# A change to a kernel

A Trainium2 kernel in raw Bass. Each change is traced through the code before it is run; then its result is given, and at the end why.

## The inputs

From the reference program:

~~~python
D_MODEL = 1024
BATCH = 1
SEQ = 512
DEPTH = 1
CONV_WIDTH = D_MODEL // 2
CONV_KERNEL = 31
N_HEADS = 8
HEAD_DIM = 64
ATT_WIDTH = N_HEADS * HEAD_DIM
N_BRANCH = 2
D_FF = -(-8 * D_MODEL // (3 * 256)) * 256
IN_COLS = 2 * CONV_WIDTH + 3 * ATT_WIDTH + N_BRANCH * D_MODEL
Q_BLOCK = 128
EPS = 1e-6
RET_HEADS = 8
RET_HEAD_DIM = 64
RET_WIDTH = RET_HEADS * RET_HEAD_DIM
RET_CHUNK = 128
MLA_HEADS = 8
MLA_NOPE_DIM = 64
MLA_ROPE_DIM = 32
MLA_V_DIM = 64
MLA_Q_RANK = 256
MLA_KV_RANK = 128
MLA_WIDTH = MLA_HEADS * MLA_V_DIM
MIX_WIDTH = RET_WIDTH + MLA_WIDTH
IN_WIDTH = 4 * RET_WIDTH + MLA_Q_RANK + MLA_KV_RANK + MLA_ROPE_DIM
D_FF_2 = 2816
CONV_WIDTH_2 = 3
ROPE_BASE = 10000.0
_drawn_inputs = setup_inputs
def setup_inputs(seed=0):
    out = dict(first_inputs(seed))
    for name, value in second_inputs(seed + 1).items():
        if name != "x":
            out[name + "_2"] = value
    return out
def setup_inputs(seed=0):
    import zlib
    import numpy as np
    out = dict(_drawn_inputs(seed))
    spreads = {}
    factors = {'pre_mix_g': 3.869,
     'post_mix_g': 3.693,
     'pre_ffn_g': 3.872,
     'post_ffn_g': 5.016,
     'conv_b': 4.258,
     'conv_ln_g': 6.907,
     'conv_ln_b': 7.653,
     'attn_norm_w_2': 3.933,
     'ret_gn_w_2': 8.0,
     'mla_q_norm_w_2': 8.0,
     'mla_kv_norm_w_2': 8.0,
     'ffn_norm_w_2': 13.995,
     'conv_b_2': 27.351,
     'final_norm_w_2': 8.355}
    for name, (base, spread) in spreads.items():
        noise = np.random.default_rng([zlib.crc32(name.encode()), seed]).standard_normal(out[name].shape)
        drawn = base * np.exp(spread * noise) if base else spread * noise
        out[name] = __import__('jax').numpy.asarray(drawn.astype(out[name].dtype))
    for name, factor in factors.items():
        out[name] = (out[name] * factor).astype(out[name].dtype)
    return out
~~~

## The kernel

This version passes the check below. Parts that the changes do not touch are left out, as marked.

~~~python
from contextlib import ExitStack
import numpy as np
import concourse.bass as bass
from concourse import mybir
F32 = mybir.dt.float32
F32R = mybir.dt.float32r
I32 = mybir.dt.int32
ACT = mybir.ActivationFunctionType
ALU = mybir.AluOpType
AX = mybir.AxisListType
P = 128
S = 512
D = 1024
DC = D // P
FF = 2816
FC = FF // P
HEADS = 8
PAIRS = HEADS // 2
HD = 64
QB = S // P
EPS = 1e-6
MLA_SCALE = (64 + 32) ** -0.5
NEG = -1e30
TAPS = 32
PAD = TAPS - 1
STAGES = [
    ("glu", 4, 8), ("qk", 4, 8), ("val", 2, 8), ("gate", 8, 8),
    ("att_out", 4, 4), ("conv_out", 4, 4), ("mix_out", 4, 8),
    ("ffn_in0", 8, 8), ("ffn_out0", 4, 8), ("ffn_in1", 8, 8), ("ffn_out1", 4, 8), ("ffn_in2", 6, 8), ("ffn_out2", 4, 6),
    ("ret_qk", 4, 8), ("ret_val", 2, 8), ("latent", 2, 8), ("ret_gate", 2, 8),
    ("up_v", 2, 1), ("up_q", 4, 2), ("up_k", 2, 1), ("mix_out2", 4, 8),
    ("up0", 8, 8), ("down0", 4, 8), ("up1", 8, 8), ("down1", 4, 8), ("up2", 6, 8), ("down2", 4, 6),
]
FFN_PARTS = [8, 8, 6]
# ... lines 35 to 42 stand in the diff
           ("ffn_norm_w_2", DC), ("conv_w_2", 3 * 2 * FC), ("conv_b_2", 2 * FC), ("final_norm_w_2", DC)]
VEC, N_VEC = {}, 0
for _name, _n in VECTORS:
    VEC[_name] = N_VEC
    N_VEC += _n
MATS = ["ident", "tri", "ones_neg", "mask_kq", "mask_qk", "ones", "block_mean"]
SMALL = {"eps": 0, "freq_ret": 1, "sign_ret": 2, "freq_mla": 3, "sign_mla": 4, "log_gamma": 5}
N_SMALL = 16
BLOCK_AT = [0, 512, 1024, 896]
BLOCK_W = [S - kb * P for kb in range(QB)]
ZW = 1280
ROW_AT = [896, 1024, 512, 0]
ROW_W = [(t + 1) * P for t in range(QB)]
HALVES = [(0, 512), (512, ZW)]
NORMS = {}
_q = 0
for _e, (_name, _n) in enumerate([("pre_mix", 8), ("conv_ln", 4), ("post_mix", 8), ("pre_ffn", 8), ("post_ffn", 8),
                                  ("attn2", 8), ("c_kv", 1), ("c_q", 2), ("ffn2", 8), ("final", 8)]):
    NORMS[_name] = (_e, _q, _n)
    _q += _n
ADDED_NORMS = ["pre_mix", "conv_ln", "post_mix", "post_ffn", "ffn2", "final"]
MADE = {"pre_mix": 0, "conv": 8, "pre_ffn": 12, "attn2": 20, "lat": 28, "gn": 31, "ffn2": 35}
MAGIC = 1.5 * 2.0 ** 23
TWO_PI = [6.28125, float(np.float32(0.0019350051879882812)), 2 * np.pi - 6.28125 - float(np.float32(0.0019350051879882812))]
# ... lines 67 to 79 left out
def positive(v):
    return not isinstance(v, int) or v > 0
def build(nc, dram, out):
    st = plan()
    off = [16512]
    def fixed(name, shape, dt=F32):
        size = int(np.prod(shape[1:])) * 4
        t = nc.alloc_sbuf_tensor_at(name, shape, dt, offset=off[0])
        off[0] += (size + 31) // 32 * 32
        return t
    x = fixed("x", [P, DC, S])
    h_hi, h_lo = (fixed(f"h_{p}", [P, DC, S], F32R) for p in ("hi", "lo"))
    raw = [fixed(f"raw{s}", [P, 8, 256]) for s in range(2)]
    w_hi = [fixed(f"w_hi{s}", [P, 8, 256], F32R) for s in range(2)]
    w_lo = [fixed(f"w_lo{s}", [P, 8, 256], F32R) for s in range(2)]
    vec, small = fixed("vec", [P, N_VEC]), fixed("small", [P, N_SMALL])
    mod, gain, c_act = fixed("mod", [P, 6 * DC]), fixed("gain", [P, 4, DC]), fixed("c_act", [P, DC])
    spare = fixed("spare", [P, 2])
    row_stat = fixed("row_stat", [P, 2, 16])
    rounded = fixed("rounded", [P, 5, P], F32R)
    ident, ones, block_mean = fixed("ident", [P, P]), fixed("ones", [P, P]), fixed("block_mean", [P, P])
    ident_r, tri_r, ones_neg_r, mask_kq_r, mask_qk_r = (rounded[:, k, :] for k in range(5))
    BASE = off[0]
    ROOM = 229344 - BASE
    def at(name, kb, shape, dt=F32):
        size = int(np.prod(shape[1:])) * 4
# ... lines 106 to 112 stand in the diff
    ada_acc = [at(f"ada_acc_{s}", 29 + s / 2, [P, P]) for s in range(2)]
    conv_tmp = at("conv_tmp", 30, [P, S])
    gates = at("gates", 32, [P, 2 * DC, S])
    u = at("u", 64, [P, 4, PAD + S])
    conv3 = at("conv3", 72.5, [P, S])
    stage_hi = at("stage_hi", 74.5, [P, 3, S], F32R)
    stage_lo = at("stage_lo", 80.5, [P, 3, S], F32R)
    t_hi, t_lo = at("t_hi", 86.5, [P, ZW], F32R), at("t_lo", 91.5, [P, ZW], F32R)
    ada_raw = [at(f"ada_raw{s}", 96.5 + 4 * s, [P, 8, P]) for s in range(2)]
    glu_sig = [at(f"glu_sig{s}", 92.5 + 2 * s, [P, S]) for s in range(2)]
    sq = [at(f"sq{s}", 74.5 + 2 * s, [P, S]) for s in range(2)]
    sq_sum = at("sq_sum", 78.5, [P, S])
    rs = at("rs", 80.5, [P, S])
    t_n = [at(f"t_n{s}", 82.5 + 2 * s, [P, S]) for s in range(2)]
    h_f = [at(f"h_f{s}", 86.5 + 2 * s, [P, S]) for s in range(2)]
    mean, ln_ms = at("mean", 90.5, [P, S]), at("ln_ms", 92.5, [P, S])
    mid_hi, mid_lo = at("mid_hi", 0, [P, DC, S], F32R), at("mid_lo", 16, [P, DC, S], F32R)
    y = at("y", 32, [P, DC, S])
    act_a = [at(f"act_a{s}", 48 + 2 * s, [P, S]) for s in range(2)]
    act_b = [at(f"act_b{s}", 52 + 2 * s, [P, S]) for s in range(2)]
    act_p = [at(f"act_p{s}", 56 + 2 * s, [P, S]) for s in range(2)]
    cos_ret, sin_ret, cos_mla, sin_mla = (at(n, 61 + 2 * k, [P, S]) for k, n in
                                          enumerate(["cos_ret", "sin_ret", "cos_mla", "sin_mla"]))
# ... lines 136 to 153 left out
    names = """in_const in_mats in_round in_vec in_x0 in_x1 in_lag in_pos ada_f0 ada_f1 ada_f2 ada_f3 ada_f4 ada_f5 ada_f6 ada_f7 ada_a0 ada_a1 raw_full0 raw_full1
        rounded c_act ada0_prod ada0_tree shift0_sum ada0_step scale0_sum mod0_cols mod0_done gain_first pads gain_done
        w_hi_done w_lo_done tile_done group_free
# ... lines 157 to 168 left out
    with ExitStack() as ctx:
        sem = {n: ctx.enter_context(nc.semaphore(n)) for n in names}
        psum = ctx.enter_context(nc.psum_tensor("psum", [P, 8 * S], F32))
        bank = [psum[:, b * S:(b + 1) * S] for b in range(8)]
# ... lines 173 to 176 left out
        raw_full = [sem["raw_full0"], sem["raw_full1"]]
        ada_full = [sem["ada_a0"], sem["ada_a1"]]
        block = ctx.enter_context(nc.Block())
        def col(name, k=0, n=1):
            return vec[:, bass.ds(VEC[name] + k, n)]
        def scol(name, k=0):
            return small[:, bass.ds(SMALL[name] + k, 1)]
        def rstds(name):
            return NORMS[name][0] + (PAIRS if name in ("ffn2", "final") else 0)
        def chunk(t, k, rows=slice(0, P)):
            return t[rows, bass.ds(k, 1), :].rearrange("p a n -> p (a n)")
        def pair_v(t):
            return t.rearrange("p (b n) -> p b n", b=QB)
        @block.sync
        def _(sp):
            sp.dma_start(small[:, :], dram["small"]).then_inc(sem["in_const"], 16)
            sp.dma_start(vec[:, :], dram["vec"]).then_inc(sem["in_vec"], 16)
            def load(stage, k, slot):
                g = stage.g0 + k
                if positive(g - 1):
                    sp.wait_ge(sem["w_lo_done"], g - 1)
                sp.dma_start(raw[slot][:, 0:stage.kc, :].rearrange("p k n -> p (k n)"),
                             dram["w_" + stage.name][bass.ds(k, 1)].rearrange("g p n -> p (g n)")).then_inc(raw_full[slot], 16)
# ... lines 200 to 207 stand in the diff
                def body(i):
                    for s in range(2):
                        load(stage, 2 * i + s, s)
                        for r in range(per):
                            load_ada(ada + (2 * i + s) * per + r, r if per > 1 else s)
                with sp.Fori(0, stage.n // 2) as i:
                    body(i)
            def load_first(*chunks):
                for c in chunks:
                    for half in range(2):
                        sp.dma_start(ada_first[:, 2 * c + half], dram["ada"][half * DC + c]).then_inc(sem[f"ada_f{c}"], 16)
            for t, k in ((ident, 0), (ones, 5), (block_mean, 6)):
                sp.dma_start(t[:, :], dram["mats"][:, k, :]).then_inc(sem["in_mats"], 16)
            load_first(0, 1, 2, 3)
            for half in range(2):
                part = slice(half * DC // 2, (half + 1) * DC // 2)
                sp.dma_start(x[:, part, :], dram["x"][:, part, :]).then_inc(sem[f"in_x{half}"], 16)
# ... lines 225 to 232 stand in the diff
                load(st["glu"], k, k % 2)
                load_ada(k, k % 2)
            stage_loads(st["qk"], 4, 2)
            stage_loads(st["val"], 12, 2)
            stage_loads(st["gate"], 16, 2)
            stage_loads(st["att_out"])
            stage_loads(st["conv_out"])
            stage_loads(st["mix_out"])
            stage_loads(st["ffn_in0"])
            sp.wait_ge(sem["made_lo"], MADE["attn2"])
            sp.dma_start(pos_i[:, :], dram["positions"].to_broadcast([P, S])).then_inc(sem["in_pos"], 16)
            for name in ["ffn_out0", "ffn_in1", "ffn_out1", "ffn_in2", "ffn_out2"]:
                stage_loads(st[name])
            sp.wait_ge(sem["mid_lo_done"], 8 + FC)
            sp.dma_start(lag[:, :], dram["lag"]).then_inc(sem["in_lag"], 16)
            for name in ["ret_qk", "ret_val", "latent", "ret_gate", "up_v", "up_q", "up_k", "mix_out2",
                         "up0", "down0", "up1", "down1", "up2", "down2"]:
                stage_loads(st[name])
            for k in range(DC):
                sp.wait_ge(sem["fin_done"], k + 1)
                sp.dma_start(out[:, k], y[:, k]).then_inc(sem["out_done"], 16)
            sp.wait_ge(sem["out_done"], 16 * DC)
        @block.tensor
        def _(pe):
# ... lines 257 to 272 left out
            def tile(stage, slot, t, x_hi, x_lo, k0=0, rows=False, ready=None, passes=range(PASSES)):
                ps, kc = bank[2 * slot + t], stage.kc
                for r in range(2 if rows else 1):
                    for n in passes:
                        w, xv = ((w_hi, x_hi), (w_lo, x_hi), (w_hi, x_lo))[n]
# ... lines 278 to 289 left out
            def first_group(stage, x_hi, x_lo, k0, ready):
                for k in range(stage.kc):
                    if k >= ready[2]:
                        pe.wait_ge(sem[ready[0]], ready[1] + k - ready[2] + 1)
                    for t in range(2):
                        for n, (w, xv) in enumerate(((w_hi, x_hi), (w_lo, x_hi), (w_hi, x_lo))):
# ... lines 296 to 299 left out
            def weights(g):
                pe.wait_ge(sem["w_lo_done"], g + 1)
# ... lines 302 to 318 left out
                if ready:
                    group(begin, 0, True)
                    group(begin, 1)
                    begin += 1
                if begin < end:
                    with pe.Fori(begin, end) as i:
                        group(i, 0)
                        group(i, 1)
            def scores(zz, q_rows, k_rows, q_at, k_at, hi, lo, start_mask):
                for kb in range(QB):
                    a, w = BLOCK_AT[kb], BLOCK_W[kb]
                    for n, (kk, qq) in enumerate(((hi, hi), (hi, lo), (lo, hi))):
                        last = mm(zz[:, a:a + w], kk[k_rows, k_at, kb * P:(kb + 1) * P], qq[q_rows, q_at, kb * P:S],
                                  start=(n == 0 and kb < 3), stop=(n == 2), skip_group_check=True)
                    if start_mask:
                        last = mm(zz[:, a:a + P], ident_r, mask_kq_r, start=False, stop=True, skip_group_check=True)
                return last
            def values(o, vs_hi, vs_lo, v_at, p_hi, p_lo):
                for kb in range(QB):
                    a, w = BLOCK_AT[kb], BLOCK_W[kb]
                    for n, (vv, aa) in enumerate(((vs_hi, p_hi), (vs_hi, p_lo), (vs_lo, p_hi))):
                        last = mm(o[:, kb * P:S], vv[:, v_at, kb * P:(kb + 1) * P], aa[:, a:a + w],
                                  start=(n == 0 and kb == 0), stop=(n == 2 and kb == QB - 1), skip_group_check=True)
# ... lines 342 to 349 stand in the diff
                if c in SCALE_SUMS:
                    pe.wait_ge(sem["scale0_sum"], SCALE_SUMS.index(c) + 1)
                if c in SHIFT_SUMS:
                    pe.wait_ge(sem["shift0_sum"], SHIFT_SUMS.index(c) + 1)
                for at_col, tile_at, parts in ((DC + c, 2 * c + 1, 2 if c in SCALE_SUMS else DC), (c, 2 * c, 1 if c in SHIFT_SUMS else DC)):
                    for k in range(parts):
                        last = mm(mod_ps[:, at_col:at_col + 1], ada_first[:, tile_at, k, :], c_act[:, k:k + 1] if parts == DC else ones[:, 0:1],
                                  start=(k == 0), stop=(k == parts - 1))
                last.then_inc(sem["mod0_cols"], 1)
            def first_products(g, k):
                if k == 0:
                    weights(g)
                if g == 0:
                    pe.wait_ge(sem["made_lo"], MADE["pre_mix"] + k + 1)
                for t in range(2):
                    for n, (w, xv) in enumerate(((w_hi, h_hi), (w_lo, h_hi), (w_hi, h_lo))):
                        last = mm(bank[2 * g + t], w[g][:, k, t * P:(t + 1) * P], xv[:, k, :],
                                  start=(n == 0 and k == 0), stop=(n == 2 and k == DC - 1))
                    if k == DC - 1:
                        last.then_inc(sem["tile_done"], 1)
            for c in range(4):
                first_columns(c)
            stat_sum("pre_mix")
            first_products(0, 0)
            first_columns(4)
            for k in range(1, 4):
                first_products(0, k)
            first_columns(5)
            first_products(0, 4)
            first_products(1, 0)
            first_columns(6)
            first_products(1, 1)
            first_products(0, 5)
            first_products(1, 2)
            first_columns(7)
            first_products(1, 3)
            first_products(0, 6)
# ... lines 387 to 393 stand in the diff
            gemm(st["qk"], h_hi, h_lo, ada=4, per=2)
            gemm(st["val"], h_hi, h_lo, rows=True, ada=12, per=2)
            def head(i, s):
                rows, n = slice(HD * s, HD * s + HD), 2 * i + s
                for r in range(2):
                    mod_column(16 + n * 2 + r, r)
                if s == 0:
                    pe.wait_ge(sem["qk_lo"], 2 * i + 2)
                scores(z, rows, rows, 0, 1, stage_hi, stage_lo, True).then_inc(sem["z_done"], 1)
                weights(st["gate"].g0 + n)
                tile(st["gate"], s, 0, h_hi, h_lo)
                tile(st["gate"], s, 1, h_hi, h_lo, passes=range(1))
                pe.wait_ge(sem["spl_done"], 2 * n + 2)
                for kb in range(QB):
                    a, w = BLOCK_AT[kb], BLOCK_W[kb]
                    for part in (t_hi, t_lo):
                        last = mm(z[:, a:a + w], tri_r, part[:, a:a + w], start=False, stop=True, skip_group_check=True)
                        for later in range(kb + 1, QB):
                            a2, w2 = BLOCK_AT[later], BLOCK_W[later]
                            last = mm(z[:, a + w - w2:a + w], ones_neg_r, part[:, a2:a2 + w2], start=False, stop=True,
                                      skip_group_check=True)
                last.then_inc(sem["cum_done"], 1)
                tile(st["gate"], s, 1, h_hi, h_lo, passes=range(1, PASSES))
# ... lines 417 to 529 left out
        def _(act):
# ... lines 531 to 535 left out
            def split_hi(stage, k, slot, half):
                g = stage.g0 + k
                act.wait_ge(raw_full[slot], 16 * (stage.g0 // 2 + half + 1))
                if positive(g - 1):
                    act.wait_ge(sem["tile_done"], 2 * g - 2)
                A(w_hi[slot][:, 0:stage.kc, :], raw[slot][:, 0:stage.kc, :], ACT.Copy).then_inc(sem["w_hi_done"], 1)
            def run(stage, evac):
                def step(i, s, final=False):
                    def ahead():
                        if not (final and s):
                            split_hi(stage, 2 * i + s + 1, 1 - s, i + s)
                        elif stage.next:
                            split_hi(stage.next, 0, 0, 0)
# ... lines 549 to 554 left out
                elif n > 2:
# ... lines 556 to 591 left out
                if func is not None:
                    if m >= 2:
                        act.wait_ge(sem["made_lo"], m - 1)
                    A(h_f[m % 2][:, :], src[:, :], func, bias=shift).then_inc(sem["hf_done"], 1)
                    hf[0] += 1
                    act.wait_ge(sem["hf_done"], hf[0])
                    src, shift = h_f[m % 2], None
                if shift is None:
                    A(dst, src[:, :], ACT.Copy).then_inc(sem["made_hi"], 1)
                else:
                    A(dst, src[:, :], ACT.Identity, bias=shift).then_inc(sem["made_hi"], 1)
            act.wait_ge(sem["in_vec"], 16)
            A(c_act[:, :], col("c", 0, DC), ACT.Silu).then_inc(sem["c_act"], 1)
            act.wait_ge(sem["c_act"], 1)
            def first_products(c):
                act.wait_ge(sem[f"ada_f{c}"], 32)
                for k in range(DC):
                    part = ada_first[:, 2 * c, k, :]
                    last = A(part, part, ACT.Copy, scale=c_act[:, k:k + 1])
                last.then_inc(sem["ada0_prod"], 1)
            nc.scalar.preload_act_table_set("natural_log_exp_and_others")
            for c in SHIFT_SUMS[:3]:
                first_products(c)
# ... lines 615 to 629 stand in the diff
            def glu(i, s, k, ahead):
                if k == 0:
                    split_hi(st["glu"], 2, 0, 1)
                elif k > 1:
                    ahead()
                arrived(st["glu"], k, 1)
                if positive(k - 1):
                    act.wait_ge(sem["group_free"], k - 1)
                A(glu_sig[s][:, :], bank[2 * s + 1], ACT.Sigmoid).then_inc(sem["sig_done"], 1)
            def qk(i, s, k, ahead):
                ahead()
                arrived(st["qk"], k, 0)
                A(qkT[:, 2 * k, :], bank[2 * s], ACT.Copy)
                arrived(st["qk"], k, 1)
                free(st["qk"], k, lambda: A(qkT[:, 2 * k + 1, :], bank[2 * s + 1], ACT.Copy))
            def rows_of(stage, dst):
                def evac(i, s, k, ahead):
                    ahead()
                    cols = slice(256 * k, 256 * k + 256)
                    arrived(stage, k, 0)
                    A(dst[:, 0:2, cols], bank[2 * s].rearrange("p (b n) -> p b n", b=2), ACT.Copy)
                    arrived(stage, k, 1)
                    free(stage, k, lambda: A(dst[:, 2:4, cols], bank[2 * s + 1].rearrange("p (b n) -> p b n", b=2), ACT.Copy))
                return evac
            run(st["glu"], glu)
# ... lines 655 to 698 left out
            def att_out(i, s, k, ahead):
# ... lines 700 to 704 left out
                elif k == 1:
                    squares("conv_ln", lambda c: (u[:, c, PAD:PAD + S], conv_tmp[:, :], conv3[:, :])[max(0, c - 1)],
                            lambda c: act.wait_ge(sem["xc_done"], c + 1))
                elif k == 2:
                    norm_rstd("conv_ln", 4 * P)
                else:
                    for c in range(4):
                        made(MADE["conv"] + c, h_hi[:, c, :], col("conv_ln_b", c), ACT.Silu)
# ... lines 713 to 749 left out
            for c in range(DC):
                made(MADE["pre_ffn"] + c, h_hi[:, c, :], mod[:, 3 * DC + c:3 * DC + c + 1])
# ... lines 752 to 787 left out
            def ret_pair(stage, i0, beside):
                def evac(_, slot, k, ahead):
                    i = i0 + k
                    for s in range(2):
# ... lines 792 to 796 left out
                        elif i < PAIRS - 1:
# ... lines 798 to 919 left out
            def conv_gated(stage, part):
                def evac(i, s, k, ahead):
# ... lines 922 to 925 left out
                    for t, buf in ((0, act_a[s]), (1, act_b[s])):
                        arrived(stage, k, t)
                        A(buf[:, :], bank[2 * s + t], ACT.Identity, scale=col("conv_w_2", 2 * 2 * FC + t * FC + chan),
                          bias=col("conv_b_2", t * FC + chan)).then_inc(sem["ident_done"], 1)
# ... lines 930 to 941 left out
        def _(dve):
            tt, ts, stt = nc.vector.tensor_tensor, nc.vector.tensor_scalar, nc.vector.scalar_tensor_tensor
            taps = [0]
            def less(out_lo, full, high):
                return tt(out_lo, full, high.bitcast(F32), ALU.subtract)
            def split_lo(stage, k, slot):
                dve.wait_ge(sem["w_hi_done"], stage.g0 + k + 1)
                less(w_lo[slot][:, 0:stage.kc, :], raw[slot][:, 0:stage.kc, :], w_hi[slot][:, 0:stage.kc, :]
                     ).then_inc(sem["w_lo_done"], 1)
            def run(stage, evac):
                def step(i, s, final=False):
                    def ahead():
                        if not (final and s):
                            split_lo(stage, 2 * i + s + 1, 1 - s)
                        elif stage.next:
                            split_lo(stage.next, 0, 0)
# ... lines 958 to 963 left out
                elif n > 2:
# ... lines 965 to 977 left out
            def normalised(m, src, g):
                stt(t_n[m % 2][:, :], src, g, rs[:, :], ALU.mult, ALU.mult).then_inc(sem["tn_done"], 1)
            def made(m0, n, src, g, dst_hi, dst_lo, shift=None, silu=False, before=None):
                for c in range(n + 1):
                    if c < n:
                        if before:
                            before(c)
                        if c >= 2:
                            dve.wait_ge(sem["made_lo"], m0 + c - 1)
                        normalised(m0 + c, src(c), g(c))
                    if c:
                        m = m0 + c - 1
                        dve.wait_ge(sem["made_hi"], m + 1)
                        full = (h_f if silu else t_n)[m % 2]
                        if shift:
                            last = stt(dst_lo[:, c - 1, :], full[:, :], shift(c - 1), dst_hi[:, c - 1, :].bitcast(F32), ALU.add, ALU.subtract)
                        else:
                            last = less(dst_lo[:, c - 1, :], full[:, :], dst_hi[:, c - 1, :])
                        last.then_inc(sem["made_lo"], 1)
            nc.vector.memset(u[:, :, 0:PAD], 0.0).then_inc(sem["pads"], 1)
            dve.wait_ge(sem["in_vec"], 16)
            dve.wait_ge(sem["c_act"], 1)
            def scale_sums(c):
                dve.wait_ge(sem[f"ada_f{c}"], 32)
                for k in range(DC):
                    part, acc = ada_first[:, 2 * c + 1, k, :], ada_first[:, 2 * c + 1, k % 2, :]
                    if k < 2:
                        last = ts(acc, part, c_act[:, k:k + 1], None, ALU.mult)
                    else:
# ... lines 1007 to 1042 stand in the diff
                if k == 0:
                    split_lo(st["glu"], 2, 0)
                elif k > 1:
                    ahead()
                dve.wait_ge(sem["sig_done"], k + 1)
                arrived(st["glu"], k, 0)
                free(st["glu"], k, lambda: tt(u[:, k, PAD:PAD + S], glu_sig[s][:, :], bank[2 * s], ALU.mult))
            sums = [conv_tmp, conv3]
            def conv_start(pair):
                for a in range(2):
                    c = 2 * pair + a
                    if taps[0] > a:
                        dve.wait_ge(sem["tap"], taps[0] - 1 + a)
                    ts(sums[a][:, :], u[:, c, 0:S], col("conv_w", c * TAPS), col("conv_b", c), ALU.mult, ALU.add).then_inc(sem["tap"], 1)
                taps[0] += 2
            def conv_tap(pair, j, before, last=False):
                for a in range(2):
                    c = 2 * pair + a
                    dve.wait_ge(sem["tap"], before - 1 + a)
                    stt(u[:, c, PAD:PAD + S] if last else sums[a][:, :], u[:, c, bass.ds(j, S)], col("conv_w", c * TAPS + j),
                        sums[a][:, :], ALU.mult, ALU.add).then_inc(sem["tap"], 1)
            def conv_beside(first):
                def evac(i, s, k, ahead):
                    ahead()
# ... lines 1067 to 1073 left out
            run(st["glu"], glu)
# ... lines 1075 to 1078 left out
            def stage_qk(i, before, q, k):
                dve.wait_ge(sem["qk_hi"], 2 * before + 2 * i + 1)
                stt(stage_lo[:, 0, :], chunk(q, i), HD ** -0.5, stage_hi[:, 0, :].bitcast(F32), ALU.mult, ALU.subtract
# ... lines 1082 to 1119 left out
            for c in range(4):
                tt(convolved(c), convolved(c), mean[:, :], ALU.subtract).then_inc(sem["xc_done"], 1)
            def gate_att(i, s, k, ahead):
                if k < 3:
                    ahead()
                else:
                    dve.wait_ge(sem["xc_done"], 4)
                    dve.wait_ge(sem["rs_done"], 2)
                    made(MADE["conv"], 4, convolved, lambda c: col("conv_ln_g", c), h_hi, h_lo, silu=True)
# ... lines 1129 to 1131 left out
                tt(gates[:, DC + 2 * k, :], gates[:, DC + 2 * k, :], bank[2 * s], ALU.mult)
                arrived(st["att_out"], k, 1)
                free(st["att_out"], k, lambda: tt(gates[:, DC + 2 * k + 1, :], gates[:, DC + 2 * k + 1, :], bank[2 * s + 1], ALU.mult))
            run(st["att_out"], gate_att)
            dve.wait_ge(sem["mod_cols"], ADA_REST)
            tt(mod[:, 2 * DC:], mod_ps[:, 2 * DC:], col("ada_b", 2 * DC, 4 * DC), ALU.add).then_inc(sem["mod_done"], 1)
            dve.wait_ge(sem["mod_done"], 1)
            tt(gain[:, 1, :], mod[:, 2 * DC:3 * DC], col("post_mix_g", 0, DC), ALU.mult).then_inc(sem["gain_done"], 1)
            stt(gain[:, 2, :], mod[:, 4 * DC:5 * DC], 1.0, col("pre_ffn_g", 0, DC), ALU.add, ALU.mult).then_inc(sem["gain_done"], 1)
            tt(gain[:, 3, :], mod[:, 5 * DC:6 * DC], col("post_ffn_g", 0, DC), ALU.mult).then_inc(sem["gain_done"], 1)
            def merged(i, s, k, ahead):
                ahead()
                dve.wait_ge(sem["gate_sig"], 2)
                for t in range(2):
                    n = 2 * k + t
                    arrived(st["conv_out"], k, t)
                    gate = lambda: tt(gates[:, n, :], gates[:, n, :], bank[2 * s + t], ALU.mult)
# ... lines 1149 to 1154 left out
                    tt(gates[:, n, :], gates[:, n, :], gates[:, DC + n, :], ALU.add).then_inc(sem["mid_f"], 1)
# ... lines 1156 to 1159 left out
            def add_normed(first, g):
                for c in range(DC + 1):
                    if c < DC:
                        if c >= 2:
                            dve.wait_ge(sem["x_odd" if c % 2 else "x_even"], first // 2 + c // 2)
                        stt(t_n[c % 2][:, :], y[:, c, :], gain[:, g, c:c + 1], rs[:, :], ALU.mult, ALU.mult).then_inc(sem["upd_step"], 1)
                    if c % 2:
                        dve.wait_ge(sem["upd_step"], first + c)
                        tt(x[:, c - 1, :], x[:, c - 1, :], t_n[0][:, :], ALU.add).then_inc(sem["x_even"], 1)
# ... lines 1169 to 1176 left out
            made(MADE["pre_ffn"], DC, lambda c: x[:, c, :], lambda c: gain[:, 2, c:c + 1], h_hi, h_lo,
                 lambda c: mod[:, 3 * DC + c:3 * DC + c + 1])
# ... lines 1179 to 1181 left out
            def gated(stage, part):
                def evac(i, s, k, ahead):
# ... lines 1184 to 1186 left out
                    free(stage, k, lambda: tt(act_p[s][:, :], act_a[s][:, :], bank[2 * s + 1], ALU.mult))
                    mid_low(DC + PART_AT[part] + k, k, s)
                return evac
            def add_to(dst, stage):
                def evac(i, s, k, ahead):
                    ahead()
                    arrived(stage, k, 0)
                    tt(dst[:, 2 * k, :], dst[:, 2 * k, :], bank[2 * s], ALU.add)
                    arrived(stage, k, 1)
                    free(stage, k, lambda: tt(dst[:, 2 * k + 1, :], dst[:, 2 * k + 1, :], bank[2 * s + 1], ALU.add))
# ... lines 1197 to 1203 left out
            made(MADE["attn2"], DC, lambda c: x[:, c, :], lambda c: col("attn_norm_w_2", c), h_hi, h_lo)
            def rotary(i, s, k, ahead):
                ahead()
                for t in range(2):
# ... lines 1208 to 1210 left out
                    elif n == 0:
                        dve.wait_ge(sem["trig"], 4)
                    dve.wait_ge(sem["sw_done"], n + 1)
                    turn = lambda: tt(rope_t[t][:, :], bank[2 * s + t], cos_ret[:, :], ALU.mult)
# ... lines 1215 to 1218 left out
                    tt(swapped[t][:, :], swapped[t][:, :], sin_ret[:, :], ALU.mult).then_inc(sem["rope_s"], 1)
# ... lines 1220 to 1224 left out
                    tt(rqk[:, n, :], rope_t[t][:, :], swapped[t][:, :], ALU.add).then_inc(sem["rp_done"], 1)
# ... lines 1226 to 1228 left out
            def key_rope():
                ps = bank[2 * 1 + 1]
                arrived(st["latent"], 1, 1)
                tt(rope_t[0][64:96, :], ps[64:96, :], cos_mla[64:96, :], ALU.mult).then_inc(sem["rope_m"], 1)
                dve.wait_ge(sem["lat_done"], 2)
                free(st["latent"], 1, lambda: tt(rope_t[1][64:96, :], ps[96:128, :], sin_mla[96:128, :], ALU.mult))
                freed(st["latent"], 1)
                dve.wait_ge(sem["rope_m"], PAIRS + 1)
                tt(kpe[64:96, :], rope_t[0][64:96, :], rope_t[1][64:96, :], ALU.add).then_inc(sem["kpe_done"], 1)
            def ret_pair(i0):
                def evac(_, slot, k, ahead):
                    i = i0 + k
                    for s in range(2):
# ... lines 1242 to 1246 left out
                        for kb in range(QB):
                            a, w = BLOCK_AT[kb], BLOCK_W[kb]
                            last = tt(rp[:, a:a + w], z[:, a:a + w], decay[n % 4][:, 0:w], ALU.mult)
# ... lines 1250 to 1256 left out
                        elif i < PAIRS - 1:
# ... lines 1258 to 1266 left out
            made(MADE["lat"], 1, lambda c: lat[:, 2, :], lambda c: col("mla_kv_norm_w_2"), lat_hi[:, 2:3], lat_lo[:, 2:3])
            dve.wait_ge(sem["rs_done"], 8)
            dve.wait_ge(sem["made_lo"], MADE["lat"] + 1)
            made(MADE["lat"] + 1, 2, lambda c: lat[:, c, :], lambda c: col("mla_q_norm_w_2", c), lat_hi, lat_lo)
            run(st["up_v"], only_ahead)
            dve.wait_ge(sem["ro_evac"], HEADS)
            def rotate(k):
                c, s = PAIRS - 1 - k, k % 2
                for t in range(2):
# ... lines 1276 to 1279 left out
                    tt(rope_t[0][64:96, :], bank[2 * s + t][64:96, :], cos_mla[64:96, :], ALU.mult).then_inc(sem["rope_m"], 1)
                    turn = lambda: tt(rope_t[1][64:96, :], bank[2 * s + t][96:128, :], sin_mla[96:128, :], ALU.mult)
# ... lines 1282 to 1288 left out
                    tt(mq[64:96, 2 * c + t, :], rope_t[0][64:96, :], rope_t[1][64:96, :], ALU.add).then_inc(sem["qrope_done"], 1)
            def queries(i, s, k, ahead):
                m, c = MADE["gn"] + k, PAIRS - 1 - k
                dve.wait_ge(sem["gn_mean"], k + 1)
                tt(rqk[:, c, :], rqk[:, c, :], o_ps, ALU.subtract).then_inc(sem["gn_xc"], 1)
# ... lines 1294 to 1298 left out
                normalised(m, rqk[:, c, :], col("ret_gn_w_2", c))
                dve.wait_ge(sem["tn_done"], m + 1)
                tt(h_f[m % 2][:, :], t_n[m % 2][:, :], rgate[:, c, :], ALU.mult).then_inc(sem["gn_y"], 1)
# ... lines 1302 to 1316 left out
            def mla_max(i, s):
# ... lines 1318 to 1324 left out
                ts(row_stat[:, s, 4:8], row_stat[:, s, 0:4], -MLA_SCALE, None, ALU.mult).then_inc(sem["nmx_done"], 1)
            def mla_norm(i, s):
# ... lines 1327 to 1330 left out
                for t in range(QB):
                    a, w = ROW_AT[t], ROW_W[t]
                    last = ts(mp[s][:, a:a + w], mp[s][:, a:a + w], row_stat[:, s, 12 + t:13 + t], None, ALU.mult)
# ... lines 1334 to 1365 left out
            made(MADE["ffn2"], DC, lambda c: x[:, c, :], lambda c: col("ffn_norm_w_2", c), h_hi, h_lo)
            def conv_gated(stage, part):
                def evac(i, s, k, ahead):
                    c0 = PART_AT[part] + k
                    ahead()
                    for t, buf in ((0, act_a[s]), (1, act_b[s])):
                        tap = lambda back: stt(buf[:, back:], bank[2 * s + t][:, 0:S - back],
                                               col("conv_w_2", ((2 - back) * 2 + t) * FC + c0), buf[:, back:], ALU.mult, ALU.add)
# ... lines 1374 to 1382 left out
                    tt(act_p[s][:, :], act_a[s][:, :], act_b[s][:, :], ALU.mult).then_inc(sem["mid_f"], 1)
# ... lines 1384 to 1390 left out
            for k in range(DC):
                stt(y[:, k, :], x[:, k, :], col("final_norm_w_2", k), rs[:, :], ALU.mult, ALU.mult).then_inc(sem["fin_done"], 1)
        @block.gpsimd
        def _(pool):
            tt, ts = nc.gpsimd.tensor_tensor, nc.gpsimd.tensor_scalar
            def sums(name):
                e, q0, n = NORMS[name]
                for q in range(q0, q0 + n):
                    pool.wait_ge(sem["sq_done"], q + 1)
                    if q == q0:
                        if e:
                            pool.wait_ge(sem["stat_done"], ADDED_NORMS.index(name))
                        last = nc.gpsimd.tensor_copy(sq_sum[:, :], sq[q % 2][:, :])
                    else:
                        pool.wait_ge(sem["sum_done"], q)
                        last = tt(sq_sum[:, :], sq_sum[:, :], sq[q % 2][:, :], ALU.add)
                    last.then_inc(sem["sum_done"], 1)
            def ada_tile(a, slot, half):
                r = ada_raw[slot]
                pool.wait_ge(ada_full[slot], 16 * (half + 1))
                tt(r[:, :, :], r[:, :, :], c_act[:, :].unsqueeze(2).to_broadcast([P, 8, P]), ALU.mult).then_inc(sem["ada_step"], 1)
                for k, n in enumerate((4, 2, 1)):
                    pool.wait_ge(sem["ada_step"], 3 * a + k + 1)
                    if n > 1:
                        tt(r[:, 0:n], r[:, 0:n], r[:, n:2 * n], ALU.add).then_inc(sem["ada_step"], 1)
# ... lines 1416 to 1436 stand in the diff
                ada_tile(2 * i, 0, i)
                ada_tile(2 * i + 1, 1, i)
            for name in ["conv_ln", "post_mix"]:
                sums(name)
            def add_odd(first):
                for c in range(1, DC, 2):
                    pool.wait_ge(sem["upd_step"], first + c + 1)
                    tt(x[:, c, :], x[:, c, :], t_n[1][:, :], ALU.add).then_inc(sem["x_odd"], 1)
            add_odd(0)
            steps = [0]
            def step(ins):
                ins.then_inc(sem["ang_step"], 1)
                steps[0] += 1
                pool.wait_ge(sem["ang_step"], steps[0])
            pool.wait_ge(sem["in_pos"], 16)
            step(nc.gpsimd.tensor_copy(pos_f[:, :], pos_i[:, :]))
            for kind, sin_t, cos_t in (("ret", sin_ret, cos_ret), ("mla", sin_mla, cos_mla)):
                step(ts(angle[:, :], pos_f[:, :], scol("freq_" + kind), None, ALU.mult))
                step(ts(turns[:, :], angle[:, :], 1 / (2 * np.pi), MAGIC, ALU.mult, ALU.add))
                step(ts(turns[:, :], turns[:, :], MAGIC, None, ALU.subtract))
                for part in TWO_PI:
                    step(ts(sin_t[:, :], turns[:, :], part, None, ALU.mult))
                    step(tt(angle[:, :], angle[:, :], sin_t[:, :], ALU.subtract))
                step(ts(angle[:, :], angle[:, :], PI, -PI, ALU.min, ALU.max))
                ts(sin_t[:, :], angle[:, :], scol("sign_" + kind), None, ALU.mult).then_inc(sem["ang_arg"], 1)
                step(ts(turns[:, :], angle[:, :], 0.0, None, ALU.max))
                step(ts(angle[:, :], angle[:, :], 0.0, None, ALU.min))
                step(tt(turns[:, :], turns[:, :], angle[:, :], ALU.subtract))
                ts(cos_t[:, :], turns[:, :], -1.0, float(np.float32(np.pi / 2)), ALU.mult, ALU.add).then_inc(sem["ang_arg"], 1)
# ... lines 1466 to 1488 left out
def stage_weights(a):
# ... lines 1490 to 1495 left out
    out = {"glu": halves(w_in[:, 0:1024], 512, 0, 4), "qk": w_in[:, 1024:2048], "val": w_in[:, 2048:2560], "gate": w_in[:, 2560:],
# ... lines 1497 to 1528 left out
~~~

## The check

Each version is built for the chip and then run in the instruction-level simulator with its race detector on. The run must end, and the outputs must be finite and agree with the reference within bounds. A version can fail by a data race, a semaphore race, a deadlock, NaN or inf, wrong values, a read of memory that it has not written, or a refusal by the build. The simulator fills memory that was never written with NaN and refuses most reads of bytes that still belong to an earlier tile.

## Change 1, to the kernel above

~~~diff
--- before.py
+++ after.py
@@ -35,8 +35,8 @@
 PART_AT = [0, 8, 16]
 ADA_FIRST = 16
 ADA_REST = 6 * DC - ADA_FIRST
-SCALE_SUMS = [0, 1, 3, 4, 5, 6, 7]
-SHIFT_SUMS = [0, 1, 3, 4, 5, 6]
+SCALE_SUMS = [1, 2, 3, 4, 5, 6, 7]
+SHIFT_SUMS = [1, 2, 3, 4, 5, 6]
 VECTORS = [("c", DC), ("ada_b", 6 * DC), ("pre_mix_g", DC), ("post_mix_g", DC), ("pre_ffn_g", DC), ("post_ffn_g", DC),
            ("conv_w", 4 * TAPS), ("conv_b", 4), ("conv_ln_g", 4), ("conv_ln_b", 4),
            ("attn_norm_w_2", DC), ("ret_gn_w_2", PAIRS), ("mla_q_norm_w_2", 2), ("mla_kv_norm_w_2", 1),
@@ -106,7 +106,7 @@
         assert kb * 1024 + size <= ROOM, (name, kb, size, ROOM)
         return nc.alloc_sbuf_tensor_at(name, shape, dt, offset=BASE + int(kb * 1024))
     ada_first = at("ada_first", 0, [P, ADA_FIRST, 8, P])
-    const_raw = at("const_raw", 96.5, [P, 5, P])
+    const_raw = at("const_raw", 86.5, [P, 5, P])
     qkT = at("qkT", 0, [P, 2 * PAIRS, S])
     v_rows = at("v_rows", 16, [P, QB, S])
     zbuf = at("zbuf", 24, [P, ZW])
@@ -200,8 +200,6 @@
             def load_ada(a, slot):
                 if positive(a - 1):
                     sp.wait_ge(sem["ada_sum"], a - 1)
-                if isinstance(a, int) and a == 0:
-                    sp.wait_ge(sem["rounded"], 1)
                 sp.dma_start(ada_raw[slot][:, :, :].rearrange("p k n -> p (k n)"),
                              dram["ada"][bass.ds(ADA_FIRST + a, 1)].rearrange("g p k n -> p (g k n)")).then_inc(ada_full[slot], 16)
             def stage_loads(stage, ada=None, per=0):
@@ -225,8 +223,8 @@
             load(st["glu"], 0, 0)
             load_first(4, 5)
             load(st["glu"], 1, 1)
+            load_first(6, 7)
             sp.dma_start(const_raw[:, :, :], dram["mats"][:, 0:5, :]).then_inc(sem["in_round"], 16)
-            load_first(6, 7)
             for s in range(2):
                 load_ada(s, s)
             for k in range(2, st["glu"].n):
@@ -342,8 +340,8 @@
                 return last
             pe.wait_ge(sem["in_mats"], 48)
             def first_columns(c):
-                if c:
-                    pe.wait_ge(sem["mod0_done"], c)
+                if c >= 4:
+                    pe.wait_ge(sem["mod0_done"], c - 3)
                 if c not in SCALE_SUMS or c not in SHIFT_SUMS:
                     pe.wait_ge(sem[f"ada_f{c}"], 32)
                     pe.wait_ge(sem["c_act"], 1)
@@ -387,7 +385,7 @@
             first_products(0, 7)
             for k in range(4, DC):
                 first_products(1, k)
-            pe.wait_ge(sem["mod0_done"], DC)
+            pe.wait_ge(sem["mod0_done"], DC - 3)
             for a in range(2):
                 mod_column(a, a)
             gemm(st["glu"], h_hi, h_lo, ada=0, per=1, steps=(1, 2))
@@ -615,15 +613,15 @@
             for half in range(2):
                 act.wait_ge(sem[f"in_x{half}"], 16)
                 squares("pre_mix", lambda c: x[:, c, :], lambda c: None, range(half * DC // 2, (half + 1) * DC // 2))
+            split_hi(st["glu"], 0, 0, 0)
             act.wait_ge(sem["in_const"], 16)
             norm_rstd("pre_mix", D, load=False)
-            split_hi(st["glu"], 0, 0, 0)
             for c in range(DC):
                 if c in (2, 4, 6):
                     first_products(SHIFT_SUMS[2 + c // 2])
                 if c == 5:
                     split_hi(st["glu"], 1, 1, 0)
-                act.wait_ge(sem["mod0_done"], c + 1)
+                act.wait_ge(sem["mod0_done"], max(1, c - 2))
                 made(MADE["pre_mix"] + c, h_hi[:, c, :], mod[:, c:c + 1])
             act.wait_ge(sem["in_round"], 16)
             A(rounded[:, :, :], const_raw[:, :, :], ACT.Copy).then_inc(sem["rounded"], 1)
@@ -1007,36 +1005,34 @@
                         dve.wait_ge(sem["ada0_step"], 7 * SCALE_SUMS.index(c) + k - 1)
                         last = stt(acc, part, c_act[:, k:k + 1], acc, ALU.mult, ALU.add)
                     last.then_inc(sem["ada0_step" if k < DC - 1 else "scale0_sum"], 1)
-            def modulate(c):
-                both = lambda t: t.rearrange("p (h c) -> p c h", h=2)[:, c, :]
-                dve.wait_ge(sem["mod0_cols"], c + 1)
+            def modulate(c, n=1):
+                both = lambda t: t.rearrange("p (h c) -> p h c", h=2)[:, :, c:c + n]
+                dve.wait_ge(sem["mod0_cols"], c + n)
                 tt(both(mod[:, 0:2 * DC]), both(mod_ps[:, 0:2 * DC]), both(col("ada_b", 0, 2 * DC)), ALU.add).then_inc(sem["mod0_done"], 1)
-                dve.wait_ge(sem["mod0_done"], c + 1)
-                stt(gain[:, 0, c:c + 1], mod[:, DC + c:DC + c + 1], 1.0, col("pre_mix_g", c), ALU.add, ALU.mult).then_inc(sem["gain_first"], 1)
-                dve.wait_ge(sem["gain_first"], c + 1)
+                dve.wait_ge(sem["mod0_done"], max(1, c - 2))
+                stt(gain[:, 0, c:c + n], mod[:, DC + c:DC + c + n], 1.0, col("pre_mix_g", c, n), ALU.add, ALU.mult).then_inc(sem["gain_first"], 1)
+                dve.wait_ge(sem["gain_first"], max(1, c - 2))
             def ahead_of(c):
                 if c == 0:
+                    split_lo(st["glu"], 0, 0)
                     dve.wait_ge(sem["rs_done"], 1)
-                if c >= 3:
-                    if c == 3:
-                        scale_sums(4)
-                    else:
-                        if c > 4:
-                            scale_sums(c)
-                        modulate(c)
-            scale_sums(0)
-            scale_sums(1)
-            modulate(0)
-            modulate(1)
-            scale_sums(3)
-            modulate(2)
+                elif c == 3:
+                    scale_sums(4)
+                elif c > 3:
+                    if c > 4:
+                        scale_sums(c)
+                    modulate(c)
+                    if c == 5:
+                        split_lo(st["glu"], 1, 1)
+            for c in range(1, 4):
+                scale_sums(c)
             for c in range(1, DC):
                 dve.wait_ge(sem["sq_done"], c + 1)
                 if c > 1:
                     dve.wait_ge(sem["sum_done"], c)
                 tt(sq_sum[:, :], sq[0][:, :] if c == 1 else sq_sum[:, :], sq[c % 2][:, :], ALU.add
                    ).then_inc(sem["sum_done"], 2 if c == 1 else 1)
-            modulate(3)
+            modulate(0, 4)
             made(MADE["pre_mix"], DC, lambda c: x[:, c, :], lambda c: gain[:, 0, c:c + 1], h_hi, h_lo, lambda c: mod[:, c:c + 1],
                  before=ahead_of)
             def glu(i, s, k, ahead):
@@ -1416,21 +1412,14 @@
                 if positive(a - 1):
                     pool.wait_ge(sem["mod_cols"], a - 1)
                 tt(ada_acc[slot][:, :], r[:, 0, :], r[:, 1, :], ALU.add).then_inc(sem["ada_sum"], 1)
-            def first_low(k):
-                pool.wait_ge(sem["w_hi_done"], k + 1)
-                tt(w_lo[k][:, :, :], raw[k][:, :, :], w_hi[k][:, :, :].bitcast(F32), ALU.subtract).then_inc(sem["w_lo_done"], 1)
             for a, c in enumerate(SHIFT_SUMS):
                 r = ada_first[:, 2 * c]
-                if c == 4:
-                    first_low(0)
                 pool.wait_ge(sem["ada0_prod"], a + 1)
                 for j, n in enumerate((4, 2, 1)):
                     if j:
                         pool.wait_ge(sem["ada0_tree"], 2 * a + j)
                     tt(r[:, 0:n], r[:, 0:n], r[:, n:2 * n], ALU.add).then_inc(sem["ada0_tree" if n > 1 else "shift0_sum"], 1)
-                if c == 5:
-                    first_low(1)
-            pool.wait_ge(sem["mod0_cols"], DC)
+            pool.wait_ge(sem["mod0_cols"], 4)
             ada_tile(0, 0, 0)
             ada_tile(1, 1, 0)
             with pool.Fori(1, ADA_REST // 2) as i:
~~~

### Trace

1. The diff in order.
- `SCALE_SUMS` and `SHIFT_SUMS` swap chunk 0 for chunk 2, so PE forms chunk 0 directly.
- `const_raw` moves from 96.5 to 86.5 KiB.
- SP: `load_ada(0)` loses its `rounded` wait, and `load_first(6, 7)` moves ahead of the `const_raw` load.
- PE: `first_columns` waits `mod0_done` >= c-3 for c >= 4 only; the final wait becomes 5.
- ACT: `split_hi(glu, 0)` moves before `norm_rstd`; the `mod0_done` waits become `max(1, c - 2)`.
- DVE: `modulate(c, n)` handles chunks 0 to 3 at once; DVE takes over both `split_lo` calls.
- Pool: `first_low` is removed; its `mod0_cols` wait falls from 8 to 4.

2. Sum lists. DVE runs `scale_sums` for 1, 2, 3, then 4 to 7, giving indices 0 to 6 in order. For chunk 1, k=2 waits `ada0_step` >= 1; for chunk 4 (index 3) it waits >= 22, with 21 increments from three chunks plus k=0. Chunk 7's k=7 waits 42+6=48, met by k=5. ACT takes `SHIFT_SUMS[:3]` = 1, 2, 3, then indices 3, 4, 5 = chunks 4, 5, 6 at c = 2, 4, 6. PE for c=0 finds it in neither list and waits `ada_f0` >= 32 and `c_act`, then runs eight products per column. For c=2 it waits `scale0_sum` >= 2 and `shift0_sum` >= 2, matching the producers' order.

3. `const_raw` placement. Its bytes per partition are 5*128*4 = 2560, so it spans 86.5 to 89 KiB. Does an early buffer use that? `t_n` ends at 86.5; `rs`, `sq` and `sq_sum` lie below; `mean` starts at 90.5, `glu_sig` and `ln_ms` at 92.5. The printed aliases are `h_f` and `t_hi`. `made("pre_mix")` passes no `func`, so ACT does not write `h_f` there; the first `h_f` use is the Silu at `att_out`, on ACT after the `rounded` copy in its FIFO. `t_hi` belongs to the attention heads, after the qk evacuations that ACT issues behind that copy. The Trainium skill's PSUM page calls the ScalarE queue strict FIFO, and completion increments of those later ACT instructions carry the order onward. Lines 136 to 153 are left out, so other aliases cannot be read. No printed conflict remains.

4. The dropped `rounded` wait. It protected `ada_raw0` at 96.5 to 100.5 while `const_raw` shared that place. With `const_raw` at 86.5, the first `ada_raw0` writer meets no older tile; `u` ends near 72.5 and `glu_sig` at 96.5. Could PE have depended on that wait for `ident_r` and the masks? The printed `head` waits `qk_lo`, which follows `qk_hi`, which follows ACT's rounding copy on ACT. That order survives without SP.

5. PSUM reads of `mod_ps`. PE writes columns for chunks 0 to 3 with no waits between them. Does DVE read the bank meanwhile? `modulate(0, 4)` waits `mod0_cols` >= 4, after the fourth chunk's last matmul. PE's `first_columns(4)` waits `mod0_done` >= 1, after that add has read the bank. Chunk 5 waits 2, set by `modulate(4)`; chunk 7 waits 4, set by `modulate(6)`; `mod_column` waits 5, set by `modulate(7)`. Each column group closes before the next `start=True`, so clearing bits over the bank harms no open sum and leaves data in place, as the Trainium skill's PSUM page states. `stat_sum` and the first products could already run beside the old `modulate(3)`, which equally had no wait between them; the batched read adds no new bank to that overlap.

6. `modulate` operands. `both(mod[:, 0:16])` becomes [P, 2, 8] sliced to [P, 2, 4] or [P, 2, 1]; all three operands match. Values read are columns 0..3 and 8..11, all written. `gain[:, 0, 0:4]`, `mod[:, 8:12]` and `col("pre_mix_g", 0, 4)` are [P, 4]. The waits are 1 for c=0, 2 for c=4, 5 for c=7, against increments 1, 2, ..., 5. ACT's `max(1, c - 2)` gives 1 for c=0..3, 2 for c=4, 5 for c=7, so each shift is present before use.

7. Split handover. DVE `split_lo(glu, 0, 0)` waits `w_hi_done` >= 1 and increments `w_lo_done` to 1; the second waits 2 and makes 2. `less` bitcasts `w_hi` as the pool did. Pool no longer increments, so the totals SP and PE expect hold, and the DVE `glu` evacuation continues with k=2. ACT's early `split_hi` waits only `raw_full0` >= 16, whose load has no semaphore wait on SP.

8. Is there a cycle?
- Start: DVE `scale_sums(1..3)` needs only loads and `c_act`. The square sums need ACT; `modulate(0, 4)` needs PE columns 0..3, which need Pool's three shift sums from ACT's early products. `stat_sum` then needs DVE's square sums, issued before `modulate(0, 4)`; `rs` follows.
- Middle: DVE c=4 waits `mod0_cols` 5. PE reaches chunk 4 after `first_products(0, 0)`, needing `w_lo_done` 1 and `made_lo` 1, both done by DVE c=1. Shift 4 comes from ACT c=2, which needs `mod0_done` 1.
- DVE c=5 waits `mod0_cols` 6: PE needs `made_lo` 4, made at DVE c=4, and shift 5 from ACT c=4. Then `split_lo(1)` needs ACT's `split_hi` at c=5, reached after ACT c=4, whose `t_n` DVE produced at c=4. No loop.
- Last: c=6 needs PE past `first_products(0, 4)` (`made_lo` 5, at DVE c=5) and `first_products(1, 0)` (`w_lo_done` 2). c=7 needs `first_products(0, 5)`, `made_lo` 6, given at DVE c=6. All are met.

9. Pool's earlier start. `ada_tile(0)` writes `ada_acc0` at 29 to 29.5 KiB and `ada_tile(1)` at 29.5 to 30. `ada_first` tiles are 4 KiB, so these lie in tile 7 (28 to 32), chunk 3's scale tile. Are other readers still there? DVE's `scale_sums(3)` precedes `scale0_sum` 3, PE reads the tile for `first_columns(3)`, and its last increment makes `mod0_cols` 4, exactly Pool's wait. Later chunks occupy 32 KiB and up; Pool's own shift sums all precede. The new threshold covers the overlap exactly.

10. SP order. `load_first(6, 7)` and `const_raw` have no waits; `load_ada(0)` and `load_ada(1)` none; `load(glu, 2)` waits `w_lo_done` >= 1, produced by DVE without needing it. Nothing blocks.

11. Weighing. Every changed count matches its producer. The riskiest new access is Pool's `ada_acc` write into tile 7, closed by `pool.wait_ge(sem["mod0_cols"], 4)`; next is `const_raw` at 86.5, where the unseen aliases leave a small doubt. The forecast is that the version passes.

Verdict before the run: it passes the check (chance of passing: 90 in 100).

### Result

The version passed the check.

## Why change 1 passed

A near version failed with a data race:

~~~text
PsumBankConflict: PSUM bank conflict (core 0): DVE READ(psum) and the earlier PE WRITE(psum) both use PSUM bank 6, partitions 0-31, and nothing orders them: the earlier instruction is PE instruction #25 and engine DVE is only synchronized with PE instructions through #16.
Prior Instruction I-938 :  PE Matmult out=[dt.float32@psum_set+3331:[[4096, 128], [1, 1]]] in=[dt.float32@ones_67_set:[[128, 128], [1, 1]], dt.float32@ada_first_69_set+6144:[[16384, 128], [1, 128]]] start_tensor_calc=True stop_tensor_calc=True tile_size=(128, 128) tile_position=(0, 0)  update:S[mod0_cols]++1
[cut]
~~~

From that version to this one (the hunks that bear on the fault; 2 others are left out):

~~~diff
--- before.py
+++ after.py
@@ -341,4 +341,6 @@
             pe.wait_ge(sem["in_mats"], 48)
             def first_columns(c):
+                if c >= 4:
+                    pe.wait_ge(sem["mod0_done"], c - 3)
                 if c not in SCALE_SUMS or c not in SHIFT_SUMS:
                     pe.wait_ge(sem[f"ada_f{c}"], 32)
@@ -1003,11 +1006,11 @@
                         last = stt(acc, part, c_act[:, k:k + 1], acc, ALU.mult, ALU.add)
                     last.then_inc(sem["ada0_step" if k < DC - 1 else "scale0_sum"], 1)
-            def modulate(c):
-                both = lambda t: t.rearrange("p (h c) -> p c h", h=2)[:, c, :]
-                dve.wait_ge(sem["mod0_cols"], c + 1)
+            def modulate(c, n=1):
+                both = lambda t: t.rearrange("p (h c) -> p h c", h=2)[:, :, c:c + n]
+                dve.wait_ge(sem["mod0_cols"], c + n)
                 tt(both(mod[:, 0:2 * DC]), both(mod_ps[:, 0:2 * DC]), both(col("ada_b", 0, 2 * DC)), ALU.add).then_inc(sem["mod0_done"], 1)
-                dve.wait_ge(sem["mod0_done"], c + 1)
-                stt(gain[:, 0, c:c + 1], mod[:, DC + c:DC + c + 1], 1.0, col("pre_mix_g", c), ALU.add, ALU.mult).then_inc(sem["gain_first"], 1)
-                dve.wait_ge(sem["gain_first"], c + 1)
+                dve.wait_ge(sem["mod0_done"], max(1, c - 2))
+                stt(gain[:, 0, c:c + n], mod[:, DC + c:DC + c + n], 1.0, col("pre_mix_g", c, n), ALU.add, ALU.mult).then_inc(sem["gain_first"], 1)
+                dve.wait_ge(sem["gain_first"], max(1, c - 2))
             def ahead_of(c):
                 if c == 0:
@@ -1030,6 +1033,5 @@
                 tt(sq_sum[:, :], sq[0][:, :] if c == 1 else sq_sum[:, :], sq[c % 2][:, :], ALU.add
                    ).then_inc(sem["sum_done"], 2 if c == 1 else 1)
-            for c in range(4):
-                modulate(c)
+            modulate(0, 4)
             made(MADE["pre_mix"], DC, lambda c: x[:, c, :], lambda c: gain[:, 0, c:c + 1], h_hi, h_lo, lambda c: mod[:, c:c + 1],
                  before=ahead_of)
~~~

The tightest place is PSUM bank 6, where PE writes `mod_ps` columns and DVE reads other columns. The rule comes from the Trainium skill's PSUM page and the message: two engines on one bank and quadrant must be ordered, even at different columns.

The near version let PE run all its columns without a `mod0_done` wait, while DVE called `modulate(c)` per chunk. Chunk 0 takes 16 matmuls and chunks 1, 2 and 3 take 3 each, so chunk 3 ends at #25. Offset 3331 is bank 6, column 259, and input offset 6144 is tile 6, chunk 3's shift tile. The DVE read is likely that of `modulate(0)`: its wait for `mod0_cols` 1 covers PE only through #16.

Two lines hold the new version. `dve.wait_ge(sem["mod0_cols"], c + n)` waits for 4 in `modulate(0, 4)`, which covers #25. After that, `pe.wait_ge(sem["mod0_done"], c - 3)` keeps chunk 4's columns until that read is done, and does the same for each later chunk. The kernel before the change was protected by `pe.wait_ge(sem["mod0_done"], c)` on every chunk but the first.

On a chip. No chip run of this version is shown, and a pass in the simulator leaves that open.

The trace in hindsight. The forecast was right. Step 5 decided it: it pairs the wait for `mod0_cols` 4 with PE's waits for `mod0_done` 1, 2 and 4, and the recount agrees. Two clauses of step 5 are false, though the verdict does not rest on them. PE does wait between chunks 0 to 3, on `scale0_sum` and `shift0_sum`; the `mod0_done` waits are gone. PE's first products could not run beside the old `modulate(3)`, because `first_products(0, 0)` waits for `made_lo` 1, which DVE gives only after the `gain_first` wait that ends `modulate(3)`. Step 11 ranks Pool's `ada_acc` write as the riskiest access; the near run shows the `mod_ps` bank was the one that broke. Step 5 passes over the bank of `stat_sum`, and step 4 passes over the producer of `qk_hi`, while step 3 itself names the aliases it cannot read; all rest on left-out lines. The pass settles these for the simulator only.

To carry over. When per-chunk handshakes between PE and DVE on one PSUM bank are batched or dropped, check that each DVE read waits for every column PE may already have issued, and that PE's next write to the bank waits for that read; disjoint columns do not help.
